# A change to a kernel

A Trainium2 kernel in raw Bass. Each change is traced through the code before it is run; then its result is given, and at the end why.

## The inputs

From the reference program:

~~~python
D_MODEL = 1024
BATCH = 1
SEQ = 1024
DEPTH = 2
DEC_BATCH = 8
DEC_SEQ = 8
PAST_LEN = 1024
PAGE_SIZE = 128
N_A_LAYERS = DEPTH // 2
N_B_LAYERS = DEPTH - N_A_LAYERS
N_HEADS = 16
HEAD_DIM = D_MODEL // N_HEADS
CONV_WIDTH = 3
D_FF = -(-8 * D_MODEL // (3 * 256)) * 256
PLE_DIM = 256
Q_BLOCK = 128
EPS = 1e-6
FORGET_BIAS_INIT = 3.0
kernel_name = "yoco_shortconv_forgetting_attn_step"
_drawn_inputs = setup_inputs
def setup_inputs(seed: int = 0) -> dict:
    key = jax.random.key(seed)
    ks = jax.random.split(key, 28)
    n_pages = PAST_LEN // PAGE_SIZE
    n_used = DEC_BATCH * n_pages
    n_pool = n_used + n_used // 4
    def nrm(k, shape, scale):
        return jax.random.normal(k, shape, jnp.float32) * scale
    return {
        'x_prompt': nrm(ks[0], (BATCH, SEQ, D_MODEL), 1.0),
        'x_sample': nrm(ks[1], (DEC_BATCH, DEC_SEQ, D_MODEL), 1.0),
        'state_conv': nrm(ks[2], (N_A_LAYERS, DEC_BATCH, CONV_WIDTH - 1, D_MODEL), 1.0),
        'cache_k': nrm(ks[3], (n_pool, PAGE_SIZE, N_HEADS, HEAD_DIM), 1.0),
        'cache_v': nrm(ks[4], (n_pool, PAGE_SIZE, N_HEADS, HEAD_DIM), 1.0),
        'cache_logf': jax.nn.log_sigmoid(FORGET_BIAS_INIT + nrm(ks[5], (n_pool, PAGE_SIZE, N_HEADS), 1.0)),
        'page_table': jax.random.permutation(ks[6], n_pool)[:n_used].reshape(DEC_BATCH, n_pages).astype(jnp.int32),
        'p_prompt': nrm(ks[7], (DEPTH, BATCH, SEQ, PLE_DIM), 1.0),
        'p_sample': nrm(ks[8], (DEPTH, DEC_BATCH, DEC_SEQ, PLE_DIM), 1.0),
        'norm_g': 1.0 + nrm(ks[9], (DEPTH, 4, D_MODEL), 0.02),
        'w_in': nrm(ks[10], (N_A_LAYERS, D_MODEL, 3 * D_MODEL), D_MODEL ** -0.5),
        'w_conv': nrm(ks[11], (N_A_LAYERS, CONV_WIDTH, D_MODEL), CONV_WIDTH ** -0.5),
        'w_out': nrm(ks[12], (N_A_LAYERS, D_MODEL, D_MODEL), D_MODEL ** -0.5),
        'g_kv': 1.0 + nrm(ks[13], (D_MODEL,), 0.02),
        'w_k': nrm(ks[14], (D_MODEL, D_MODEL), D_MODEL ** -0.5),
        'w_v': nrm(ks[15], (D_MODEL, D_MODEL), D_MODEL ** -0.5),
        'w_f': nrm(ks[16], (D_MODEL, N_HEADS), D_MODEL ** -0.5),
        'b_f': FORGET_BIAS_INIT + nrm(ks[17], (N_HEADS,), 0.1),
        'w_q': nrm(ks[18], (N_B_LAYERS, D_MODEL, D_MODEL), D_MODEL ** -0.5),
        'w_o': nrm(ks[19], (N_B_LAYERS, D_MODEL, D_MODEL), D_MODEL ** -0.5),
        'w_gate': nrm(ks[20], (DEPTH, D_MODEL, D_FF), D_MODEL ** -0.5),
        'w_up': nrm(ks[21], (DEPTH, D_MODEL, D_FF), D_MODEL ** -0.5),
        'w_down': nrm(ks[22], (DEPTH, D_FF, D_MODEL), D_FF ** -0.5),
        'w_ple': nrm(ks[23], (DEPTH, PLE_DIM, D_MODEL), PLE_DIM ** -0.5),
        'w_ple_gate': nrm(ks[24], (DEPTH, D_MODEL, D_MODEL), D_MODEL ** -0.5),
    }
def setup_inputs(seed=0):
    import zlib
    import numpy as np
    out = dict(_drawn_inputs(seed))
    spreads = {}
    factors = {'g_kv': 2.74}
    for name, (base, spread) in spreads.items():
        noise = np.random.default_rng([zlib.crc32(name.encode()), seed]).standard_normal(out[name].shape)
        drawn = base * np.exp(spread * noise) if base else spread * noise
        out[name] = __import__('jax').numpy.asarray(drawn.astype(out[name].dtype))
    for name, factor in factors.items():
        out[name] = (out[name] * factor).astype(out[name].dtype)
    return out
~~~

## The kernel

This version passes the check below. Parts that the changes do not touch are left out, as marked.

~~~python
from contextlib import ExitStack
import concourse.bass as bass
from concourse import mybir
F32 = mybir.dt.float32
F32R = mybir.dt.float32r
I32 = mybir.dt.int32
ALU = mybir.AluOpType
ACT = mybir.ActivationFunctionType
AX_X = mybir.AxisListType.X
ds = bass.ds
P = 128
D = 1024
C = D // P
SEQ = 1024
NB, NQ = 8, 8
NS = NB * NQ
T = SEQ + NS
H, DH = 16, 64
D_FF = 2816
PLE = 256
PAGE, NPG, POOL = 128, 8, 80
EPS = 1e-6
SCALE = DH ** -0.5
MASKED = -1e30
TILES = [(0, 384), (384, 384), (768, T - 768)]
NT = len(TILES)
# ... lines 27 to 33 stand in the diff
for _name, _ns, _nb in STAGES:
    SLAB0[_name], BLK0[_name] = _s, _b
    _s, _b = _s + _ns, _b + _nb
SLABS, BLKS = _s, _b
RAWS = 3
HLS = 2
ACCS = 2 * NT
# ... lines 41 to 45 left out
ROW_G, ROW_KV, ROW_CONV, ROW_STATE, NVEC = 0, 8, 9, 12, 28
REG = C * T * 4
B0 = 16640
A_H, A_XH, A_XL, A_Y, A_G = (B0 + i * REG for i in range(5))
A_RAW = B0 + 5 * REG
A_WH = A_RAW + RAWS * 4096
A_STG = A_WH + HLS * 4096
A_RB = A_STG + 8192
A_MISC = A_RB + 4352
def trunk(nc, ins, outs):
# ... lines 56 to 60 left out
    kT_dram = nc.dram_tensor("kT_scratch", [D, T], F32).ap()
    fsum_dram = nc.dram_tensor("fsum_scratch", [2, H, SEQ], F32R).ap()
    def sb(name, shape, dt, off):
        return nc.alloc_sbuf_tensor_at(name, shape, dt, offset=off)
    h = sb("h", [P, C, T], F32, A_H)
    xs_hi = sb("xs_hi", [P, C, T], F32R, A_XH)
# ... lines 67 to 73 stand in the diff
    w_lo = [sb(f"w_lo{i}", [P, 1024], F32R, A_RAW + 4096 * i) for i in range(RAWS)]
    bgate = sb("bgate", [P, C, T], F32, A_Y)
    mix_hi = sb("mix_hi", [P, C, T], F32R, A_Y)
    zconv = sb("zconv", [P, C, T], F32, A_G)
    mix_lo = sb("mix_lo", [P, C, T], F32R, A_G)
    NPAD = SEQ + 2
    cup = sb("cup", [P, NPAD + NB * (NQ + 2)], F32, A_STG)
# ... lines 81 to 85 left out
    rbB = sb("rbB", [P, T], F32, A_RB)
# ... lines 87 to 103 left out
    rows_out = [sb(f"rows_out{i}", [P, D], F32, A_STG + 4096 * i) for i in range(2)]
    off = A_MISC
    def misc(name, shape, dt=F32):
        nonlocal off
        n = 4
        for s in shape[1:]:
            n *= s
        t = sb(name, shape, dt, off)
        off += (n + 31) // 32 * 32
        assert off <= 229344
        return t
    vecT = misc("vecT", [P, C, NVEC])
    ident = misc("ident", [P, P])
    ones = misc("ones", [P, 1])
    eps_c = misc("eps_c", [P, 1])
    tok_dev = misc("tok_dev", [P, TOKS * NT])
    tok_inv = misc("tok_inv", [P, TOKS * NT])
    warm = misc("warm", [P, 5])
# ... lines 122 to 127 stand in the diff
    ident_r = sb("ident_r", [P, P], F32R, off + 1024)
    wf_raw = misc("wf_raw", [P, C, H])
    wf_hi = misc("wf_hi", [P, C, H], F32R)
    wf_lo = misc("wf_lo", [P, C, H], F32R)
    lf = misc("lf", [P, NTB, H])
    bf = misc("bf", [H, 1])
    ptab = misc("ptab", [1, NB * NPG], I32)
    segm = misc("segm", [H, NS])
    one16 = misc("one16", [H, 1])
    fsum_new = misc("fsum_new", [H, NS])
# ... lines 138 to 145 stand in the diff
    q_high = [sb(f"q_high{i}", [DH + 4, SEQ], F32R, A_XH + 16384 * i + 12288) for i in range(2)]
# ... lines 147 to 177 stand in the diff
    SSUM = {"n_ffn0": ssum, "n_kv": ssum_kv, "n_ffn1": ssum}
    PSQ = {"n_ffn0": psq, "n_kv": psq_kv, "n_ffn1": psq}
    with ExitStack() as ctx:
        psum = ctx.enter_context(nc.psum_tensor("psum", [P, 8, 512], F32))
        def sem(name):
            return ctx.enter_context(nc.semaphore(name))
        def acc(b, t):
            return psum[:, 3 * (b % 2) + t, 0:TILES[t][1]]
        raw_landed = [sem(f"raw_landed{i}") for i in range(RAWS)]
        hi_ready = sem("hi_ready")
        lo_ready = sem("lo_ready")
        slab_used = sem("slab_used")
        acc_ready = sem("acc_ready")
        acc_free = sem("acc_free")
# ... lines 192 to 196 left out
        tr_act, tr_dve = sem("tr_act"), sem("tr_dve")
        rows_stored = [sem(f"rows_stored{i}") for i in range(2)]
# ... lines 199 to 229 left out
        kT_stored = sem("kT_stored")
        wf_landed, wf_hi_s, wf_lo_s = sem("wf_landed"), sem("wf_hi_s"), sem("wf_lo_s")
        f_acc, f_z = sem("f_acc"), sem("f_z")
        f_act, f_step = sem("f_act"), sem("f_step")
        f_stored = sem("f_stored")
# ... lines 235 to 243 stand in the diff
        pt_ready, pt_act, pt_dve = sem("pt_ready"), sem("pt_act"), sem("pt_dve")
        pv_done, rinv_s, o_taken = sem("pv_done"), sem("rinv_s"), sem("o_taken")
# ... lines 246 to 248 left out
        kpage_landed = [sem(f"kpage_landed{i}") for i in range(NPG)]
        vpage_landed = [sem(f"vpage_landed{i}") for i in range(NPG)]
# ... lines 251 to 261 left out
        TR_X, TR_K, TR_V = 0, NTB, 2 * NTB
        ROWS0 = {TR_K: 0, TR_V: NTB - 8}
        QBS = (7, 6, 1, 0, 5, 4, 3, 2)
        NI = len(QBS)
# ... lines 266 to 275 left out
        S_AT = (0, 2, 4, 0, 1, 3, 0, 2)
# ... lines 277 to 284 left out
            return [(g, 0, nb)] if nb <= 4 else [(g, 0, 4), (g + 1, 4, nb - 4)]
        def groups_through(i):
# ... lines 287 to 292 stand in the diff
            if isinstance(b, int) and b == 0:
                return 13, 7, 6
# ... lines 295 to 327 left out
        def _(sp):
            def cols(w, c0, n=P, k=C):
                return w[:, ds(c0, n)].rearrange("(k p) n -> p k n", p=P)
            def load(n, src, k, width, i=None, per=0):
                slot = n % RAWS
                if n in (SLAB0["ffn0"] + 1, SLAB0["ffn1"] + 1) and i is None:
                    sp.wait_ge(acc_ready, ready(BLK0["out" if n < SLAB0["o"] else "o"] + 6, 2, True))
                elif i is not None:
                    sp.wait_ge(slab_used, i * per + n)
                elif n >= RAWS:
                    sp.wait_ge(slab_used, n)
                sp.dma_start(raw[slot][:, :].rearrange("p (k n) -> p k n", k=k), src)\
                    .then_inc(raw_landed[slot], 16)
            def plain(name, w, skip=0, take=C):
                for m in range(skip, take):
                    load(SLAB0[name] + m, cols(w, m * P), C, P)
# ... lines 344 to 368 left out
            def ple(layer):
                rows = w_ple[layer].rearrange("(k p) n -> p k n", p=P)
                for u in range(2):
                    load(SLAB0[f"pp{layer}"] + u, rows[:, :, u * 512:(u + 1) * 512], 2, 512)
                plain(f"pg{layer}", w_ple_gate[layer])
            ffn("ffn0", 0)
# ... lines 375 to 385 stand in the diff
                sp.dma_start(kpage[pg][:, :], k_pages[ds(page, 1)].rearrange("o t d -> (o t) d"))\
# ... lines 387 to 398 stand in the diff
                    sp.wait_ge(rows_stored[1], 16 * 5)
                if g >= 4:
                    for q in range((g - 4) * 6, min((g - 3) * 6, NB * NPG)):
                        page = sp.value_load(ptab[0:1, q:q + 1], min_val=0, max_val=POOL - 1)
                        sp.dma_start(lf_page[:, q, :], cache_logf[ds(page, 1)].rearrange("o t h -> (o t) h"))\
                            .then_inc(lfpage_landed, 16)
            sp.wait_ge(pv_done, NPAIRS)
            for pg in range(4, NPG):
                load_k(0, pg)
            with sp.Fori(1, NB) as b:
                for pg in range(NPG):
                    sp.wait_ge(kpage_used, b * NPG + (pg + 1 - NPG))
# ... lines 411 to 421 left out
        def _(pool):
# ... lines 423 to 425 left out
            for tb, (t0, n) in enumerate(TOKB):
                dst = x_nat[:, tb, :] if tb < 8 else xs_nat[:, :]
# ... lines 428 to 468 left out
            def store_rows(tr0, prompt, sample):
                for tb, (t0, n) in enumerate(TOKB):
                    pool.wait_ge(tr_act, tr0 + tb + 1)
                    pool.wait_ge(tr_dve, tr0 + tb + 1)
                    dst = prompt[t0:t0 + n, :] if tb < 8 else sample
                    r = ROWS0[tr0] + tb
                    pool.dma_start(dst, rows_out[r % 2][0:n, :]).then_inc(rows_stored[r % 2], 16)
            pool.wait_ge(acc_free, ACCS + NT * (BLK0["k"] + 8))
            pool.dma_start(kT_dram.rearrange("(c p) t -> p c t", p=P), y[:, :, :]).then_inc(kT_stored, 16)
            pool.wait_ge(f_step, 2)
            pool.dma_start(logf_prompt[0].rearrange("(b p) h -> p b h", p=P), lf[:, 0:8, :])\
                .then_inc(f_stored, 16)
            pool.dma_start(logf_sample.rearrange("b t h -> (b t) h"), lf[P - NS:P, 8, :]).then_inc(f_stored, 16)
# ... lines 482 to 485 left out
            mask(causal[:, :], [[-1, P]], 0, 1)
            pool.wait_ge(f_step, 7)
# ... lines 488 to 494 stand in the diff
                queries = qo[DH * hh:DH * hh + DH, mm, 0:SEQ]
                if g > 1:
                    pool.wait_ge(s_ready, NI * (g - 1))
                for half in range(2):
                    part = slice(DH * half, DH * half + DH)
                    pool.dma_start(k_hh[hh][part, :], keys).then_inc(head_landed[hh], 16)
                    pool.dma_start(q_hl[hh][part, :], queries).then_inc(head_landed[hh], 16)
                pool.dma_start(q_high[hh][0:DH, :], queries).then_inc(head_landed[hh], 16)
            def load_rows(g):
                for t, r in ((k_low, DH), (q_high, DH + 2)):
# ... lines 505 to 516 stand in the diff
                t0, n = TOKB[tb]
                pool.wait_ge(tr_act, TR_V + tb + 1)
                pool.wait_ge(tr_dve, TR_V + tb + 1)
                if tb < 8:
                    pool.dma_start(v_prompt[0, t0:t0 + n].rearrange("t h d -> t (h d)"), v_keys[:, tb, :])\
                        .then_inc(v_stored, 16)
                else:
                    pool.dma_start(v_sample.rearrange("b t h d -> (b t) (h d)"), rows_out[NTB % 2][0:n, :])\
                        .then_inc(rows_stored[NTB % 2], 16)
            load_head(0)
            pool.wait_ge(consts, 6)
            pool.wait_ge(fs_stored, 32)
# ... lines 529 to 534 stand in the diff
            low_parts(1)
            store_v(8)
            v_pages = cache_v.rearrange("n t h d -> n t (h d)")
            def load_v(b):
                for pg in range(NPG):
                    pool.wait_ge(spv_done, b * (NPG + 1) + (pg + 1))
                    page = pool.value_load(ptab[0:1, ds(b * NPG + pg, 1)], min_val=0, max_val=POOL - 1)
# ... lines 542 to 546 left out
            pool.memset(nexpand[:, :], 0.0).then_inc(consts, 1)
# ... lines 548 to 592 left out
        def _(act_e):
            A = nc.scalar.activation
            def hi(n, gain=None, i=None, per=0, multiplied=None):
                out, src = w_hi[n % HLS], raw[n % RAWS]
                if i is None:
                    act_e.wait_ge(raw_landed[n % RAWS], n // RAWS * 16 + 16)
                    if multiplied is None:
                        act_e.wait_ge(slab_used, n + 1)
                    else:
                        act_e.wait_ge(acc_ready, multiplied)
                else:
                    act_e.wait_ge(raw_landed[n % RAWS], i * (per // RAWS * 16) + (n // RAWS * 16 + 16))
                    act_e.wait_ge(slab_used, i * per + (n + 1))
                if gain is None:
                    A(out[:, :], src[:, :], ACT.Copy).then_inc(hi_ready, 1)
                else:
                    for c in range(C):
# ... lines 610 to 615 stand in the diff
            def block_squares(name, src, m, done, count):
                act_e.wait_ge(done, count)
                if m >= 3:
                    act_e.wait_ge(psq_added, PSQ0[name][1] + m - 2)
                dst = SSUM[name] if m == 0 else PSQ[name][m % 2]
                A(dst[:, :], src[:, m, :], ACT.Square).then_inc(psq_ready, 1)
# ... lines 622 to 628 left out
            def joint(name, y_, squares, post_row, pre_row, ffn_slab):
                b, n0, b0 = JOINT[name], SLAB0[name], BLK0[name]
                def take(m, t):
# ... lines 632 to 635 left out
                    dst = ssum if m == 0 else squares[m % 2]
# ... lines 637 to 639 left out
                def high(t, half):
                    t0, n = TILES[t]
                    act_e.wait_ge(h_dve, 6 * b + 2 * t + half + 1)
                    for c in range(4 * half, 4 * half + 4):
                        ins = A(xs_hi[:, c, t0:t0 + n], h[:, c, t0:t0 + n], ACT.Copy,
                                scale=vecT[:, c, pre_row:pre_row + 1])
# ... lines 646 to 719 left out
            def x_squares(t):
# ... lines 721 to 729 left out
                A(x_dev[:, 3 * t:3 * t + 3], x_sum[:, 3 * t:3 * t + 3], ACT.Sqrt, bias=eps_c[:, :], scale=1.0 / D)\
                    .then_inc(x_std, 1)
            def x_row_kept(t):
                t0, n = TILES[t]
                act_e.wait_ge(x_row, t + 1)
                A(rbB[:, t0:t0 + n], psum[:, 6 + t % 2, 0:n], ACT.Copy).then_inc(x_kept, 1)
            def row(tr0, tb, bank=None):
# ... lines 737 to 745 stand in the diff
            act_e.wait_ge(consts, 3)
            A(warm[:, 4:5], eps_c[:, :], ACT.Sqrt)
            for tb in range(3):
# ... lines 749 to 752 left out
            A(vecT[:, :, :].rearrange("p c n -> p (c n)"), psum[:, 6, 0:C * NVEC], ACT.Copy).then_inc(vec_done, 1)
# ... lines 754 to 778 left out
            def ffn(layer):
# ... lines 780 to 812 left out
                def last_gained(t):
                    t0, nn = TILES[t]
                    act_e.wait_ge(last_squared, NT * layer + t + 1)
                    A(y[:, C - 1, t0:t0 + nn], y[:, C - 1, t0:t0 + nn], ACT.Copy,
                      scale=vecT[:, C - 1, post_row:post_row + 1]).then_inc(y_gained, 1)
# ... lines 818 to 941 left out
            hi_run(SLAB0["k"] + 3, 5, ROW_KV)
            hi_run(SLAB0["q"], 1, ROW_G + 4)
            act_e.wait_ge(f_z, NT + 1)
            A(flog[:, :], fz[:, :], ACT.Abs).then_inc(f_act, 1)
            act_e.wait_ge(f_act, 1)
            A(flog[:, :], flog[:, :], ACT.Exp, scale=-1.0).then_inc(f_act, 1)
# ... lines 948 to 973 stand in the diff
                    act_e.wait_ge(pt_ready, groups_through(i - 2))
                A(prob[i % 2][:, 0:(QBS[i % NI] + 1) * P], s_view(i), ACT.Exp, bias=nmx[:, i % 4:i % 4 + 1],
                  accum_out=rsum[:, i % 16:i % 16 + 1]).then_inc(exp_done, 1)
            def take_probT(i):
                for g, kb, nb in groups(i):
                    if g % 2 == 0:
# ... lines 980 to 982 left out
                        A(probT[i % 4][:, kb:kb + nb, :], psum[:, 5, 0:nb * P].rearrange("p (c t) -> p c t", c=nb),
                          ACT.Copy).then_inc(pt_act, 1)
# ... lines 985 to 1015 left out
            def out_back(b):
                act_e.wait_ge(so_tr, b + 1)
                cols = ds(b * NQ + SEQ, NQ)
# ... lines 1019 to 1057 left out
        def _(dve):
# ... lines 1059 to 1061 left out
            def lo(n, gain=None, i=None, per=0):
                part_hi, part = w_hi[n % HLS], raw[n % RAWS]
                out = w_lo[n % RAWS]
                dve.wait_ge(hi_ready, n + 1 if i is None else i * per + (n + 1))
                if gain is None:
                    V.tensor_tensor(out[:, :], part[:, :], part_hi[:, :].bitcast(F32), ALU.subtract).then_inc(lo_ready, 1)
                else:
                    for c in range(C):
                        k = slice(c * P, (c + 1) * P)
# ... lines 1071 to 1076 stand in the diff
            def tile_ready(blk, t, last=False, two=False, second=0):
                dve.wait_ge(acc_ready, ready(blk, t, two, second))
                if last:
                    dve.sem_inc(slab_used, 1)
# ... lines 1081 to 1087 left out
            dve.sem_inc(acc_free, ACCS)
# ... lines 1089 to 1095 left out
            def x_low(t):
                t0, n = TILES[t]
                dve.wait_ge(tr_dve, 3 * t + 3)
                dve.wait_ge(xs_hi_ready, XS0["in"] + t + 1)
                for c in range(C):
                    ins = V.scalar_tensor_tensor(xs_lo[:, c, t0:t0 + n], h[:, c, t0:t0 + n], vecT[:, c, ROW_G:ROW_G + 1],
                                                 xs_hi[:, c, t0:t0 + n].bitcast(F32), ALU.mult, ALU.subtract)
                ins.then_inc(xs_ready, 1)
            def x_inverse(t):
                dve.wait_ge(x_std, t + 1)
                V.reciprocal(x_inv[:, 3 * t:3 * t + 3], x_dev[:, 3 * t:3 * t + 3]).then_inc(x_ready, 1)
            def row(tr0, tb, bank=None):
# ... lines 1108 to 1116 stand in the diff
            V.memset(x_sum[:, :], 0.0).then_inc(x_zero, 1)
            for tb in range(6):
                take_in(tb)
# ... lines 1120 to 1122 left out
            for tb in range(6, NTB):
# ... lines 1124 to 1131 left out
            with dve.Fori(0, C // 2) as i:
                for u in range(2):
                    m = i * 2 + u
                    mm = ds(m, 1)
# ... lines 1136 to 1140 left out
                    def after(k):
# ... lines 1142 to 1188 left out
                    dve.sem_inc(conv_step, 1)
                    after(CONV_STEPS - 1)
                    dve.sem_inc(conv_step, 1)
                    dve.wait_ge(z_hi, i * 2 + (u + 1))
                    V.tensor_tensor(f(mix_lo[:, mm, :]), f(zconv[:, mm, :]), f(mix_hi[:, mm, :]).bitcast(F32), ALU.subtract)\
                        .then_inc(mix_ready, 1)
            def plain(name, dst, gain_next, scale=None, gain=None, squares=None, after=None, skip=0,
                      scale_of=None):
                n0, b0 = SLAB0[name], BLK0[name]
                for m in range(C):
                    if m < skip or scale_of and m == skip:
# ... lines 1200 to 1206 stand in the diff
                            if t == 1:
                                lo_run(n0 + skip + 1, 1, gain)
                            scale_of(t)
                        tile_ready(b0 + m, t, t == NT - 1 and not (scale_of and m == 0))
                        if scale is None:
                            V.tensor_copy(dst[:, m, t0:t0 + n], acc(b0 + m, t)).then_inc(acc_free, 1)
                        else:
                            V.scalar_tensor_tensor(dst[:, m, t0:t0 + n], acc(b0 + m, t), scale, rbB[:, t0:t0 + n],
                                                   ALU.mult, ALU.mult).then_inc(acc_free, 1)
                    if squares and m > 1:
                        add_squares(squares, m - 1)
                    if after:
                        after(m)
                if squares:
                    add_squares(squares, C - 1)
# ... lines 1222 to 1525 left out
            for t, (t0, n) in enumerate(TILES):
                dve.wait_ge(f_acc, t + 1)
                V.tensor_tensor(fz[:, t0:t0 + n], psum[0:H, 6 + t % 2, 0:n], rbB[0:H, t0:t0 + n], ALU.mult).then_inc(f_z, 1)
            dve.wait_ge(f_z, NT)
            V.tensor_scalar(fz[:, :], fz[:, :], bf[:, 0:1], None, ALU.add).then_inc(f_z, 1)
            dve.wait_ge(f_act, 3)
            V.scalar_tensor_tensor(flog[:, :], fz[:, :], 0.0, flog[:, :], ALU.min, ALU.subtract)\
                .then_inc(f_step, 1)
            def key_row(m):
                if m == 0:
                    dve.wait_ge(f_tr, 1)
# ... lines 1537 to 1571 stand in the diff
            def take_probT(i):
                for g, kb, nb in groups(i):
                    if g % 2:
# ... lines 1575 to 1579 left out
            def inverse(g):
                dve.wait_ge(exp_done, NI * (g + 1))
                c = NI * (g % 2)
                V.reciprocal(rinv[:, c:c + NI, 0], rsum[:, c:c + NI]).then_inc(rinv_s, 1)
# ... lines 1584 to 1609 left out
            def queries(b, par):
                cols = ds(b * NQ + SEQ, NQ)
# ... lines 1612 to 1635 left out
            def out_back(b):
                dve.wait_ge(so_tr, b + 1)
                cols = ds(b * NQ + SEQ, NQ)
# ... lines 1639 to 1696 left out
        def _(pe):
            M = nc.tensor.matmul
# ... lines 1699 to 1702 left out
            def slab(n, i=None, per=0):
                pe.wait_ge(lo_ready, n + 1 if i is None else i * per + (n + 1))
            def weights(n, k):
                return w_hi[n % HLS][:, k], w_lo[n % RAWS][:, k]
            def tile_in_parts(blocks, xh, xl, xs0, t):
                t0, n = TILES[t]
                pe.wait_ge(xs_hi_ready, xs0 + t + 1)
                for out, sl in blocks:
                    for c in range(C):
                        wh, wl = weights(sl, slice(c * P, (c + 1) * P))
# ... lines 1713 to 1738 left out
            def transposes_in(tr0, src_of):
                for tb, (t0, n) in enumerate(TOKB):
                    g = tr0 + tb
                    if g >= 3:
                        pe.wait_ge(tr_act, g - 2)
                        pe.wait_ge(tr_dve, g - 2)
                    for half in range(2):
                        for c in range(4):
                            ins = src_of(tb, t0, n, half, c, 2 * (g % 3) + half)
                        ins.then_inc(tr_ready, 1)
# ... lines 1749 to 1829 left out
            def plain(name, xh, xl, xs0=None, after=None, start=0, stop=C, after_tile=None):
                for m in range(start, stop):
                    slab(SLAB0[name] + m)
                    block8(BLK0[name] + m, m, SLAB0[name] + m, xh, xl, xs0, after_tile)
                    if after:
                        after(m)
# ... lines 1836 to 1948 left out
            def ffn(layer):
# ... lines 1950 to 1987 left out
                def down(n, blk, chunks, par, last=False):
                    pe.wait_ge(hid_ready, chunks * NT + NT)
                    for s in range(2):
                        slab(n + s)
                        for m in range(4):
                            for t, (t0, nn) in enumerate(TILES):
                                pe.wait_ge(acc_free, blk * NT + ((4 * s + m) * NT + t + 1))
                                for c in range(2):
                                    wh, wl = weights(n + s, slice(c * 512 + m * P, c * 512 + (m + 1) * P))
# ... lines 1997 to 2006 left out
            def ple(layer):
                n0, b0 = SLAB0[f"pg{layer}"], BLK0[f"pg{layer}"]
                q = TOKS * layer + 2 * NT
                def embedded(m, t):
                    (t0, n), g = TILES[t], emb_item(layer, m, t)
                    pe.wait_ge(acc_free, g + 1)
                    for c in range(2):
                        wh, wl = weights(n0 - 2 + m // 4, slice(c * 512 + (m % 4) * P, c * 512 + (m % 4 + 1) * P))
# ... lines 2015 to 2039 left out
                for m in range(1, C):
                    slab(n0 + m)
                    for t, (t0, n) in enumerate(TILES):
                        g = gate_item(layer, m, t)
                        pe.wait_ge(acc_free, g + 1)
                        for c in range(C):
                            wh, wl = weights(n0 + m, slice(c * P, (c + 1) * P))
# ... lines 2047 to 2085 left out
            def out_of(src):
                def go(tb, t0, n, half, c, bank):
                    return nc.tensor.transpose(psum[0:n, bank, c * P:(c + 1) * P], src[:, 4 * half + c, t0:t0 + n],
                                               ident[:, :])
                return go
            def key_row(tb):
                g, (t0, n) = TR_K + tb, TOKB[tb]
                if tb == 0:
                    pe.wait_ge(f_step, 1)
# ... lines 2095 to 2097 left out
                    ins.then_inc(f_tr, 1)
                    pe.wait_ge(f_step, 2)
                pe.wait_ge(tr_act, g)
                pe.wait_ge(tr_dve, g)
                for half in range(2):
                    for c in range(4):
                        ins = out_of(y)(tb, t0, n, half, c, 6 + half)
                    ins.then_inc(tr_ready, 1)
# ... lines 2106 to 2117 stand in the diff
                    ins = nc.tensor.transpose(psum[0:H, 6 + tb // 4, (tb % 4) * P:(tb % 4 + 1) * P], lf[:, tb, :],
# ... lines 2119 to 2129 stand in the diff
                g, qb = i // NI, QBS[i % NI]
                hh, b = g % 2, S_AT[i % NI]
                if i % NI == 0:
                    pe.wait_ge(aug_landed[hh], 32 * (g // 2 + 1))
# ... lines 2134 to 2172 left out
            def spread(g):
                pe.wait_ge(rinv_s, g + 1)
                pe.wait_ge(pt_act, HEADG // 2 * (g + 1) + (1 if g < H - 1 else 0))
                for k in range(0, NI, 2):
                    for u in range(2):
                        qb = QBS[k + u]
# ... lines 2179 to 2186 stand in the diff
                transpose_probs(i)
                if i % 2 == 0 and i:
# ... lines 2189 to 2193 left out
            pe.sem_inc(st_ready, 3)
            pe.sem_inc(spv_done, NPG + 1)
# ... lines 2196 to 2335 left out
    arrays, ins, outs = {}, [], []
# ... lines 2337 to 2345 left out
~~~

## The check

Each version is built for the chip and then run in the instruction-level simulator with its race detector on. The run must end, and the outputs must be finite and agree with the reference within bounds. A version can fail by a data race, a semaphore race, a deadlock, NaN or inf, wrong values, a read of memory that it has not written, or a refusal by the build. The simulator fills memory that was never written with NaN and refuses most reads of bytes that still belong to an earlier tile.

## Change 1, to the kernel above

~~~diff
--- before.py
+++ after.py
@@ -27,7 +27,7 @@
 TOKB = [(128 * i, 128) for i in range(8)] + [(SEQ, NS)]
 NTB = len(TOKB)
 STAGES = [("in", 24, 24), ("out", 8, 8), ("ffn0", 66, 132), ("pp0", 2, 8), ("pg0", 8, 8),
-          ("k", 8, 8), ("q", 8, 8), ("v", 8, 8), ("o", 8, 8), ("ffn1", 66, 132), ("pp1", 2, 8),
+          ("k", 8, 8), ("q", 8, 8), ("v", 24, 6), ("o", 8, 8), ("ffn1", 66, 132), ("pp1", 2, 8),
           ("pg1", 8, 8)]
 SLAB0, BLK0 = {}, {}
 _s = _b = 0
@@ -67,7 +67,6 @@
     xs_lo = sb("xs_lo", [P, C, T], F32R, A_XL)
     y_mix = sb("y_mix", [P, C, T], F32, A_XH)
     y = sb("y", [P, C, T], F32, A_Y)
-    vT = sb("vT", [P, C, T], F32, A_Y)
     qo = sb("qo", [P, C, T], F32, A_G)
     raw = [sb(f"raw{i}", [P, 1024], F32, A_RAW + 4096 * i) for i in range(RAWS)]
     w_hi = [sb(f"w_hi{i}", [P, 1024], F32R, A_WH + 4096 * i) for i in range(HLS)]
@@ -122,6 +121,7 @@
     x_sum = misc("x_sum", [P, NTB])
     x_dev = misc("x_dev", [P, NTB])
     x_inv = misc("x_inv", [P, NTB])
+    v_inv = misc("v_inv", [P, NTB])
     convT = misc("convT", [P, C, 2 + 2 * NB])
     causal = sb("causal", [P, P], F32, off)
     causal_r = sb("causal_r", [P, P], F32R, off + 512)
@@ -138,8 +138,9 @@
     conv_rows = sb("conv_rows", [2 + 2 * NB, D], F32, A_STG)
     fz = sb("fz", [H, T], F32, A_G + 6 * T * 4)
     flog = sb("flog", [H, T], F32, A_G + 7 * T * 4)
-    k_raw = sb("k_raw", [P, SEQ], F32, A_RAW + 4096)
-    q_raw = sb("q_raw", [P, SEQ], F32, A_WH + 4096)
+    raw_first = sb("raw_first", [P, SEQ], F32, A_XL + 4736)
+    raw_next = sb("raw_next", [P, SEQ], F32, A_RAW)
+    aug = sb("aug", [P, SEQ], F32, A_RB)
     k_hh = [sb(f"k_hh{i}", [P, SEQ], F32R, A_XH + 16384 * i) for i in range(2)]
     k_low = [sb(f"k_low{i}", [DH + 4, SEQ], F32R, A_XH + 16384 * i + 4096) for i in range(2)]
     q_hl = [sb(f"q_hl{i}", [P, SEQ], F32R, A_XH + 16384 * i + 8192) for i in range(2)]
@@ -147,31 +148,31 @@
     fsum = sb("fsum", [H, SEQ], F32, A_STG)
     fsum_hi = sb("fsum_hi", [H, SEQ], F32R, A_STG + 4096)
     fsum_lo = sb("fsum_lo", [H, SEQ], F32R, A_STG)
-    prob = [sb(f"prob{i}", [P, SEQ], F32, A_Y + 4736 + 4096 * i) for i in range(2)]
+    prob = [sb(f"prob{i}", [P, SEQ], F32, A_XL + 4736 + 4096 * i) for i in range(2)]
     probT = [sb(f"probT{i}", [P, 8, P], F32, off) for i, off in
-             enumerate((A_Y, A_Y + 12928, A_Y + 17024, A_Y + 29792))]
-    v_keys = sb("v_keys", [P, 8, D], F32, A_XL)
-    nmx = sb("nmx", [P, 8], F32, A_Y + 4608)
-    rsum = sb("rsum", [P, 2 * 8], F32, A_Y + 4096)
-    rinv = sb("rinv", [P, 2 * 8, 1], F32, A_Y + 4160)
-    rinv_row = sb("rinv_row", [P, 512], F32, A_XL + 32768)
+             enumerate((A_XL, A_XL + 12928, A_XL + 17024, A_XL + 29792))]
+    v_keys = sb("v_keys", [P, 8, D], F32, A_Y)
+    nmx = sb("nmx", [P, 8], F32, A_XL + 4608)
+    rsum = sb("rsum", [P, 2 * 8], F32, A_XL + 4096)
+    rinv = sb("rinv", [P, 2 * 8, 1], F32, A_XL + 4160)
+    rinv_row = sb("rinv_row", [P, 512], F32, A_Y + 32768)
     NK = NPG * PAGE
     kT = [sb(f"kT{i}", [P, C, 512], F32, A_XH + 16384 * i) for i in range(2)]
-    v_page = sb("v_page", [P, NPG, D], F32, A_XL)
-    sprob = sb("sprob", [P, NK + NS], F32, A_Y)
+    v_page = sb("v_page", [P, NPG, D], F32, A_Y)
+    sprob = sb("sprob", [P, NK + NS], F32, A_XL)
     o_rows = sb("o_rows", [P, 2 * P], F32, A_STG + 2560)
-    sstat = sb("sstat", [P, 8], F32, A_Y + 4704)
+    sstat = sb("sstat", [P, 8], F32, A_STG + 3584)
     kpage = [sb(f"kpage{i}", [P, D], F32, off) for i, off in
-             enumerate([A_RAW, A_RAW + 8192, A_WH, A_RB] + [A_Y + 4736 + 4096 * i for i in range(4)])]
-    k_newT = sb("k_newT", [P, C, NS], F32, A_Y + 21120)
+             enumerate([A_RAW + 4096, A_RAW + 8192, A_WH, A_RB] + [A_XL + 4736 + 4096 * i for i in range(4)])]
+    k_newT = sb("k_newT", [P, C, NS], F32, A_XL + 21120)
     lf_page = sb("lf_page", [P, NB * NPG, H], F32, A_STG + 4096)
-    nexpand = sb("nexpand", [H, P], F32, A_Y + 23680)
-    qsel = sb("qsel", [NQ, P], F32, A_Y + 24192)
-    wmask = sb("wmask", [NQ, 120], F32, A_Y + 24704)
-    cum_new = [sb(f"cum_new{i}", [H, NS], F32, A_Y + 25184 + 256 * i) for i in range(2)]
-    v_new = sb("v_new", [NS, D], F32, A_Y + 25696)
-    sprobT = sb("sprobT", [P, NPG + 1, P], F32, A_Y + 29792)
-    cum = sb("cum", [H, NK], F32, A_RAW + 4096)
+    nexpand = sb("nexpand", [H, P], F32, A_XL + 23680)
+    qsel = sb("qsel", [NQ, P], F32, A_XL + 24192)
+    wmask = sb("wmask", [NQ, 120], F32, A_XL + 24704)
+    cum_new = [sb(f"cum_new{i}", [H, NS], F32, A_XL + 25184 + 256 * i) for i in range(2)]
+    v_new = sb("v_new", [NS, D], F32, A_XL + 25696)
+    sprobT = sb("sprobT", [P, NPG + 1, P], F32, A_XL + 29792)
+    cum = sb("cum", [H, NK], F32, A_RAW)
     lf_pageT = sb("lf_pageT", [H, NK], F32, A_WH + 4096)
     QW = 32
     qdiag = [sb(f"qdiag{i}", [P, C, QW], F32, A_STG + 512 + 1024 * i) for i in range(2)]
@@ -235,9 +236,10 @@
         f_tr = sem("f_tr")
         fs_stored = sem("fs_stored")
         v_stored = sem("v_stored")
+        v_col, v_col_kept = sem("v_col"), sem("v_col_kept")
         aug_one, mask_ready = sem("aug_one"), sem("mask_ready")
         head_landed = [sem(f"head_landed{i}") for i in range(2)]
-        head_raw_landed = sem("head_raw_landed")
+        head_raw_landed = [sem(f"head_raw_landed{i}") for i in range(2)]
         aug_landed = [sem(f"aug_landed{i}") for i in range(2)]
         low_split = sem("low_split")
         s_ready, s_max, exp_done = sem("s_ready"), sem("s_max"), sem("exp_done")
@@ -287,6 +289,16 @@
             return groups(i)[-1][0] + 1
         def o_view(u, qb):
             return psum[DH * u:DH * u + DH, 7, P * (qb // 2):P * (qb // 2) + P]
+        V_PASSES, V_UNITS = 3, 6
+        V0 = SLAB0["v"]
+        V_END = NT * (BLK0["v"] + 6)
+        def v_unit_ready(tb, half):
+            return NT * BLK0["v"] + 2 * tb + half + 1
+        def v_slab_used(s):
+            return HLS + V0 + s + 1
+        V_FIRST_CHUNKS = 2 * C + 4
+        def head_raw(g):
+            return raw_next if g else raw_first
         def ready(blk, t, two=False, second=0):
             return blk * NT + (2 * t + second + 1 if two else second * NT + t + 1)
         def st_before(b):
@@ -375,11 +387,12 @@
             ple(0)
             plain("k", w_k)
             plain("q", w_q[0])
-            plain("v", w_v)
+            for k in range(V_PASSES * C):
+                load(V0 + k, w_v[(k % C) * P:(k % C + 1) * P, :].rearrange("p (o n) -> p o n", o=1), 1, D)
             sp.dma_start(ptab[:, :], page_table.rearrange("(o b) n -> o (b n)", o=1)).then_inc(tab_landed, 16)
             sp.wait_ge(tab_landed, 16)
-            sp.wait_ge(acc_ready, NT * (BLK0["v"] + 8))
             sp.wait_ge(kT_stored, 16)
+            sp.wait_ge(slab_used, v_slab_used(V_FIRST_CHUNKS - 1))
             k_pages = cache_k.rearrange("n t h d -> n t (h d)")
             def load_k(b, pg):
                 page = sp.value_load(ptab[0:1, ds(b * NPG + pg, 1)], min_val=0, max_val=POOL - 1)
@@ -387,12 +400,14 @@
                     .then_inc(kpage_landed[pg], 16)
             for g in range(H):
                 hh, mm = g % 2, g // 2
-                if g:
+                if g == 1:
+                    sp.wait_ge(acc_ready, V_END)
+                elif g:
                     sp.wait_ge(low_split, 2 * g)
-                sp.dma_start(k_raw[0:DH, :], kT_dram[DH * g:DH * g + DH, 0:SEQ]).then_inc(head_raw_landed, 16)
-                sp.dma_start(q_raw[DH:P, :], qo[DH * hh:DH * hh + DH, mm, 0:SEQ]).then_inc(head_raw_landed, 16)
+                sp.dma_start(head_raw(g)[0:DH, :], kT_dram[DH * g:DH * g + DH, 0:SEQ]).then_inc(head_raw_landed[hh], 16)
+                sp.dma_start(head_raw(g)[DH:P, :], qo[DH * hh:DH * hh + DH, mm, 0:SEQ]).then_inc(head_raw_landed[hh], 16)
                 if g == 2:
-                    sp.wait_ge(acc_free, ACCS + NT * (BLK0["v"] + 8))
+                    sp.wait_ge(acc_free, ACCS + V_END)
                     for pg in range(4):
                         load_k(0, pg)
                 if g == 4:
@@ -488,7 +503,7 @@
             pool.dma_start(fsum_dram[0], fsum_hi[:, :]).then_inc(fs_stored, 16)
             pool.dma_start(fsum_dram[1], fsum_lo[:, :]).then_inc(fs_stored, 16)
             pool.wait_ge(kT_stored, 16)
-            pool.wait_ge(acc_ready, NT * (BLK0["v"] + 8))
+            pool.wait_ge(slab_used, v_slab_used(V_FIRST_CHUNKS - 1))
             def load_head(g):
                 hh, mm = g % 2, g // 2
                 keys = kT_dram[DH * g:DH * g + DH, 0:SEQ]
@@ -505,12 +520,12 @@
                     pool.dma_start(t[g % 2][r:r + 2, :], fsum_dram[:, g, :]).then_inc(aug_landed[g % 2], 16)
             def low_parts(g):
                 hh = g % 2
-                pool.wait_ge(head_raw_landed, 32 * (g + 1))
+                pool.wait_ge(head_raw_landed[hh], 32 * (g // 2 + 1))
                 pool.wait_ge(head_landed[hh], 80 * (g // 2 + 1))
-                nc.gpsimd.tensor_tensor(k_low[hh][0:DH, :], k_raw[0:DH, :], k_hh[hh][0:DH, :].bitcast(F32), ALU.subtract)\
+                nc.gpsimd.tensor_tensor(k_low[hh][0:DH, :], head_raw(g)[0:DH, :], k_hh[hh][0:DH, :].bitcast(F32), ALU.subtract)\
                     .then_inc(low_split, 1)
                 pool.wait_ge(low_split, 2 * g + 1)
-                nc.gpsimd.tensor_tensor(q_hl[hh][DH:P, :], q_raw[DH:P, :], q_hl[hh][DH:P, :].bitcast(F32), ALU.subtract)\
+                nc.gpsimd.tensor_tensor(q_hl[hh][DH:P, :], head_raw(g)[DH:P, :], q_hl[hh][DH:P, :].bitcast(F32), ALU.subtract)\
                     .then_inc(low_split, 1)
                 pool.wait_ge(low_split, 2 * g + 2)
             def store_v(tb):
@@ -529,6 +544,7 @@
             pool.wait_ge(aug_one, 3)
             load_rows(0)
             low_parts(0)
+            pool.wait_ge(acc_ready, V_END)
             load_head(1)
             pool.wait_ge(aug_one, 5)
             load_rows(1)
@@ -610,6 +626,12 @@
                         ins = A(out[:, c * P:(c + 1) * P], src[:, c * P:(c + 1) * P], ACT.Copy,
                                 scale=vecT[:, c, gain:gain + 1])
                     ins.then_inc(hi_ready, 1)
+            def hi_v(s):
+                n = V0 + s
+                act_e.wait_ge(raw_landed[n % RAWS], n // RAWS * 16 + 16)
+                act_e.wait_ge(slab_used, n + 1)
+                A(w_hi[n % HLS][:, :], raw[n % RAWS][:, :], ACT.Copy, scale=vecT[:, s % C, ROW_KV:ROW_KV + 1])\
+                    .then_inc(hi_ready, 1)
             def hi_run(n, count, gain=None):
                 for j in range(n, n + count):
                     hi(j, gain)
@@ -737,9 +759,6 @@
                 g, r, n = tr0 + tb, ROWS0[tr0] + tb, TOKB[tb][1]
                 bank = 2 * (g % 3) if bank is None else bank
                 act_e.wait_ge(tr_ready, 2 * g + 1)
-                if tr0 == TR_V and tb < 8:
-                    A(v_keys[:, tb, 0:512], psum[:, bank, :], ACT.Copy).then_inc(tr_act, 1)
-                    return
                 if r >= 2:
                     act_e.wait_ge(rows_stored[r % 2], 16 * (r // 2))
                 A(rows_out[r % 2][0:n, 0:512], psum[0:n, bank, :], ACT.Copy).then_inc(tr_act, 1)
@@ -948,26 +967,51 @@
             act_e.wait_ge(f_act, 2)
             A(flog[:, :], flog[:, :], ACT.Ln, bias=ones[0:H, :]).then_inc(f_act, 1)
             for m in range(C):
-                hi_run(SLAB0["q"] + m + 1, 1, ROW_G + 4 if m < C - 1 else ROW_KV)
+                if m < C - 1:
+                    hi_run(SLAB0["q"] + m + 1, 1, ROW_G + 4)
+                else:
+                    hi_v(0)
                 row(TR_K, m, 6)
             row(TR_K, 8, 6)
-            hi_run(SLAB0["v"] + 1, 3, ROW_KV)
+            for s in range(1, 4):
+                hi_v(s)
             act_e.wait_ge(f_step, 6)
             act_e.wait_ge(rows_stored[1], 16 * 4)
             A(fsum_hi[:, :], fsum[:, :], ACT.Copy).then_inc(f_act, 1)
-            hi_run(SLAB0["v"] + 4, 4, ROW_KV)
-            act_e.wait_ge(acc_free, ACCS + NT * (BLK0["v"] + 8))
-            act_e.wait_ge(aug_one, 1)
-            for hh in range(2):
-                A(k_low[hh][DH:DH + 4, :], k_raw[DH:DH + 4, :], ACT.Copy).then_inc(aug_one, 1)
-                A(q_high[hh][DH:DH + 4, :], k_raw[DH:DH + 4, :], ACT.Copy, scale=-1.0).then_inc(aug_one, 1)
+            for s in range(4, 7):
+                hi_v(s)
+            act_e.wait_ge(v_col, 1)
+            A(v_inv[:, :], psum[:, 7, 0:NTB], ACT.Copy).then_inc(v_col_kept, 1)
             act_e.wait_ge(consts, 6)
             A(causal_r[:, :], causal[:, :], ACT.Copy).then_inc(mask_ready, 1)
             A(ident_r[:, :], ident[:, :], ACT.Copy).then_inc(mask_ready, 1)
-            for tb in range(NTB):
-                if tb == 8:
+            hi_v(7)
+            hi_v(8)
+            def aug_rows(hh):
+                A(k_low[hh][DH:DH + 4, :], aug[DH:DH + 4, :], ACT.Copy).then_inc(aug_one, 1)
+                A(q_high[hh][DH:DH + 4, :], aug[DH:DH + 4, :], ACT.Copy, scale=-1.0).then_inc(aug_one, 1)
+            def value_row(tb):
+                n, k = TOKB[tb][1], 2 * tb % V_UNITS
+                act_e.wait_ge(acc_ready, v_unit_ready(tb, 0))
+                if tb < 8:
+                    dst = v_keys[:, tb, 0:512]
+                else:
                     act_e.wait_ge(fs_stored, 32)
-                row(TR_V, tb)
+                    act_e.wait_ge(rows_stored[1], 16 * 4)
+                    dst = rows_out[1][0:n, 0:512]
+                A(dst, psum[0:n, k, :], ACT.Copy, scale=v_inv[0:n, tb:tb + 1]).then_inc(tr_act, 1)
+            act_e.wait_ge(kT_stored, 16)
+            act_e.wait_ge(v_col_kept, 1)
+            for p in range(V_PASSES):
+                for tb in range(3 * p, 3 * p + 3):
+                    value_row(tb)
+                for s in range(C * p + C + 1, min(C * p + 2 * C + 1, V_PASSES * C)):
+                    hi_v(s)
+                    if s == V_FIRST_CHUNKS + 1:
+                        act_e.wait_ge(aug_one, 1)
+                        aug_rows(0)
+            act_e.wait_ge(acc_ready, V_END)
+            aug_rows(1)
             def exps(i):
                 act_e.wait_ge(s_max, i + 1)
                 if i >= 2:
@@ -1071,6 +1115,11 @@
                         ins = V.scalar_tensor_tensor(out[:, k], part[:, k], vecT[:, c, gain:gain + 1],
                                                      part_hi[:, k].bitcast(F32), ALU.mult, ALU.subtract)
                     ins.then_inc(lo_ready, 1)
+            def lo_v(s):
+                n = V0 + s
+                dve.wait_ge(hi_ready, n + 1)
+                V.scalar_tensor_tensor(w_lo[n % RAWS][:, :], raw[n % RAWS][:, :], vecT[:, s % C, ROW_KV:ROW_KV + 1],
+                                       w_hi[n % HLS][:, :].bitcast(F32), ALU.mult, ALU.subtract).then_inc(lo_ready, 1)
             def lo_run(n, count, gain=None):
                 for j in range(n, n + count):
                     lo(j, gain)
@@ -1108,9 +1157,6 @@
                 g, r, n = tr0 + tb, ROWS0[tr0] + tb, TOKB[tb][1]
                 bank = 2 * (g % 3) + 1 if bank is None else bank
                 dve.wait_ge(tr_ready, 2 * g + 2)
-                if tr0 == TR_V and tb < 8:
-                    V.tensor_copy(v_keys[:, tb, 512:D], psum[:, bank, :]).then_inc(tr_dve, 1)
-                    return
                 if r >= 2:
                     dve.wait_ge(rows_stored[r % 2], 16 * (r // 2))
                 V.tensor_copy(rows_out[r % 2][0:n, 512:D], psum[0:n, bank, :]).then_inc(tr_dve, 1)
@@ -1200,7 +1246,9 @@
                         pass
                     elif m < C - 1:
                         lo_run(n0 + m + 1, 1, gain)
-                    elif gain_next != "none":
+                    elif gain_next == "v":
+                        lo_v(0)
+                    else:
                         lo_run(n0 + m + 1, 1, gain_next)
                     for t, (t0, n) in enumerate(TILES):
                         if scale_of and m == 0:
@@ -1537,35 +1585,54 @@
                     V.tensor_copy(lf[:, :, :], psum[:, 6, 0:NTB * H].rearrange("p (b n) -> p b n", b=NTB))\
                         .then_inc(f_step, 1)
                 row(TR_K, m, 7)
-            plain("q", qo, ROW_KV, scale=SCALE, gain=ROW_G + 4, after=key_row)
+            plain("q", qo, "v", scale=SCALE, gain=ROW_G + 4, after=key_row)
             row(TR_K, 8, 7)
             V.memset(segm[:, :], 1.0).then_inc(f_step, 1)
             V.memset(one16[:, :], 1.0).then_inc(f_step, 1)
             dve.wait_ge(f_step, 4)
             V.memset(segm[:, :].rearrange("p (b t) -> p b t", b=NB)[:, :, 0:1], 0.0).then_inc(f_step, 1)
             dve.wait_ge(kT_stored, 16)
-            def forget_sums(m):
-                if m == 1:
-                    dve.wait_ge(f_tr, 3)
-                    dve.wait_ge(f_step, 5)
-                    dve.wait_ge(rows_stored[0], 16 * 5)
-                    V.tensor_tensor_scan(fsum[:, :], one16[:, :].broadcast_to([H, SEQ]),
-                                         psum[0:H, 6:8, :].rearrange("p a b -> p (a b)"), 0.0,
-                                         ALU.mult, ALU.add).then_inc(f_step, 1)
-                elif m == 4:
-                    dve.wait_ge(f_act, 4)
-                    V.tensor_tensor(fsum_lo[:, :], fsum[:, :], fsum_hi[:, :].bitcast(F32), ALU.subtract)\
-                        .then_inc(f_step, 1)
-                    dve.wait_ge(f_tr, 4)
-                    V.tensor_tensor_scan(fsum_new[:, :], segm[:, :], psum[0:H, 6, P - NS:P], 0.0, ALU.mult, ALU.add)\
-                        .then_inc(f_step, 1)
-                elif m == 6:
-                    V.memset(k_raw[DH:DH + 4, :], 1.0).then_inc(aug_one, 1)
-            plain("v", vT, "none", scale=1.0, gain=ROW_KV, after=forget_sums)
-            for tb in range(NTB):
-                if tb == 8:
+            lo_v(1)
+            lo_v(2)
+            dve.wait_ge(f_tr, 3)
+            dve.wait_ge(f_step, 5)
+            dve.wait_ge(rows_stored[0], 16 * 5)
+            V.tensor_tensor_scan(fsum[:, :], one16[:, :].broadcast_to([H, SEQ]),
+                                 psum[0:H, 6:8, :].rearrange("p a b -> p (a b)"), 0.0,
+                                 ALU.mult, ALU.add).then_inc(f_step, 1)
+            for s in range(3, 6):
+                lo_v(s)
+            dve.wait_ge(f_act, 4)
+            V.tensor_tensor(fsum_lo[:, :], fsum[:, :], fsum_hi[:, :].bitcast(F32), ALU.subtract).then_inc(f_step, 1)
+            dve.wait_ge(f_tr, 4)
+            V.tensor_tensor_scan(fsum_new[:, :], segm[:, :], psum[0:H, 6, P - NS:P], 0.0, ALU.mult, ALU.add)\
+                .then_inc(f_step, 1)
+            lo_v(6)
+            dve.wait_ge(v_col, 1)
+            V.memset(aug[DH:DH + 4, :], 1.0).then_inc(aug_one, 1)
+            lo_v(7)
+            lo_v(8)
+            def value_row(tb):
+                n, k = TOKB[tb][1], 2 * tb % V_UNITS + 1
+                dve.wait_ge(acc_ready, v_unit_ready(tb, 1))
+                if tb % 3 == 2:
+                    dve.sem_inc(slab_used, 1)
+                if tb < 8:
+                    dst = v_keys[:, tb, 512:D]
+                else:
                     dve.wait_ge(fs_stored, 32)
-                row(TR_V, tb)
+                    dve.wait_ge(rows_stored[1], 16 * 4)
+                    dst = rows_out[1][0:n, 512:D]
+                V.tensor_scalar(dst, psum[0:n, k, :], v_inv[0:n, tb:tb + 1], None, ALU.mult).then_inc(tr_dve, 1)
+            dve.wait_ge(v_col_kept, 1)
+            for p in range(V_PASSES):
+                for tb in range(3 * p, 3 * p + 3):
+                    value_row(tb)
+                for s in range(C * p + C + 1, min(C * p + 2 * C + 1, V_PASSES * C)):
+                    lo_v(s)
+            dve.wait_ge(tr_act, TR_V + NTB)
+            dve.wait_ge(tr_dve, TR_V + NTB)
+            dve.sem_inc(acc_free, V_PASSES * V_UNITS)
             def maxes(i):
                 dve.wait_ge(s_ready, i + 1)
                 V.reduce_max(nmx[:, i % 4:i % 4 + 1], s_view(i), AX_X, negate=True).then_inc(s_max, 1)
@@ -2106,12 +2173,7 @@
             pe.wait_ge(acc_free, ACCS + NT * (BLK0["k"] + 8))
             plain("q", xs_hi, xs_lo, after=key_row)
             key_row(8)
-            def forget_rows(m):
-                if m == 3:
-                    pe.wait_ge(f_step, 6)
-                    nc.tensor.transpose(psum[0:H, 6, 0:P], lf[:, 8, :], ident[:, :]).then_inc(f_tr, 1)
-                if m:
-                    return
+            def forget_rows():
                 pe.wait_ge(tr_act, TR_V)
                 pe.wait_ge(tr_dve, TR_V)
                 for tb in range(8):
@@ -2119,11 +2181,39 @@
                                               ident[:, :])
                     if tb % 4 == 3:
                         ins.then_inc(f_tr, 1)
-            plain("v", xs_hi, xs_lo, after=forget_rows)
-            pe.wait_ge(acc_free, ACCS + NT * (BLK0["v"] + 8))
-            transposes_in(TR_V, out_of(vT))
-            pe.wait_ge(tr_act, TR_V + NTB)
-            pe.wait_ge(tr_dve, TR_V + NTB)
+            def inverse_columns():
+                pe.wait_ge(f_step, 6)
+                nc.tensor.transpose(psum[0:H, 6, 0:P], lf[:, 8, :], ident[:, :]).then_inc(f_tr, 1)
+                for tb in range(NTB):
+                    t0, n = TOKB[tb]
+                    ins = M(psum[0:n, 7, tb:tb + 1], rbB[0:1, t0:t0 + n], ones[0:1, 0:1], start=True, stop=True)
+                ins.then_inc(v_col, 1)
+            for p in range(V_PASSES):
+                for c in range(C):
+                    s = C * p + c
+                    slab(V0 + s)
+                    wh, wl = w_hi[(V0 + s) % HLS], w_lo[(V0 + s) % RAWS]
+                    for tb in range(3 * p, 3 * p + 3):
+                        t0, n = TOKB[tb]
+                        xh, xl = xs_hi[:, c, t0:t0 + n], xs_lo[:, c, t0:t0 + n]
+                        for half in range(2):
+                            k = 2 * (tb - 3 * p) + half
+                            cols = slice(512 * half, 512 * half + 512)
+                            if c == 0 and p == 0:
+                                pe.wait_ge(acc_free, NT * BLK0["v"] + k + 1)
+                            elif c == 0:
+                                pe.wait_ge((tr_act, tr_dve)[half], TR_V + tb - 2)
+                            M(psum[0:n, k, :], xh, wh[:, cols], start=c == 0, stop=False)
+                            M(psum[0:n, k, :], xh, wl[:, cols], start=False, stop=False)
+                            ins = M(psum[0:n, k, :], xl, wh[:, cols], start=False, stop=c == C - 1)
+                            if c == C - 1:
+                                ins.then_inc(acc_ready, 1)
+                    if c < C - 1:
+                        ins.then_inc(slab_used, 1)
+                    if s == 0:
+                        forget_rows()
+                    elif s == 4:
+                        inverse_columns()
             pe.wait_ge(mask_ready, 2)
             pe.wait_ge(f_step, 8)
             def scores(i):
@@ -2179,8 +2269,14 @@
                         ins = M(psum[DH * u:DH * u + DH, 5, P * (qb // 2):P * (qb // 2) + P],
                                 rinv[:, NI * (g % 2) + k + u, :].broadcast_to([P, DH]), ident[:, :], start=True, stop=True)
                 ins.then_inc(rinv_spread, 1)
+            pe.wait_ge(tr_act, TR_V + NTB - 2)
+            pe.wait_ge(tr_dve, TR_V + NTB - 2)
             scores(0)
+            pe.wait_ge(tr_act, TR_V + NTB - 1)
+            pe.wait_ge(tr_dve, TR_V + NTB - 1)
             scores(1)
+            pe.wait_ge(tr_act, TR_V + NTB)
+            pe.wait_ge(tr_dve, TR_V + NTB)
             for i in range(NITEMS):
                 if i + 2 < NITEMS:
                     scores(i + 2)
~~~

### Trace

1. Hunks in order.
 - STAGES: "v" goes from 8 slabs and 8 blocks to 24 and 6.
 - Buffers: `vT` goes; `v_inv` joins misc; `raw_first`, `raw_next`, `aug` replace `k_raw`, `q_raw`. prob, probT, nmx, rsum, rinv, sprob and the sample tensors move to A_XL. `v_keys`, `v_page`, `rinv_row` move to A_Y. `sstat` moves to A_STG+3584, and `kpage[0]` and `cum` swap raw slots.
 - Semaphores: `v_col`, `v_col_kept`; `head_raw_landed` is split by parity. Helpers are added.
 - SP: 24 row chunks of `w_v`; head loads start earlier.
 - Pool: head 0 starts earlier, head 1 after V_END.
 - ACT and DVE: `hi_v`, `lo_v`, `value_row`, `aug_rows`; the TR_V branch of `row` goes.
 - PE: token-major V in three passes over banks 0 to 5, inverse columns in bank 7, staged waits before scores.

2. Space. A_MISC = 223744, limit 229344, room 5600. Misc without tok_dev and tok_inv: 896+512+32+32+32+256 (four [P,9] at 64)+576+1536+576+32+256+256+32+256 = 5280. That leaves 320 for two tok tensors, 160 each, so TOKS*NT may reach 40. TOKS is in left-out lines; its uses (`2 * NT` plus a few) suggest about 9 or 10, 128 each, total 5536. This probably fits. `causal`, `causal_r`, `ident_r` cover exactly the 1536 bytes of wf_*, so `v_inv` does not shift them onto `lf`.

3. Numbering. SLAB0: k 108, q 116, v 124, o 148, ffn1 156. BLK0["v"] = 24+8+132+8+8+8+8 = 196, even, so unit k of pass 0 is acc item 588+k, in bank k. The waits `NT * BLK0["v"] + k + 1` give 589 to 594; 594 = 6+588, all of q evacuated. Later blocks keep parity. Slabs shift by 16: `w_hi` parity is kept and `n % RAWS` shifts, but counts use `n // RAWS` over all slabs from 0.

4. Does the V product compute the right thing? Chunk c is rows c*128 of w_v, `[P,1,1024]`, and the gain is `vecT[:, s % C, ROW_KV...]`. `M(psum[0:n,k,:], xh, wh[:, cols])` gives n tokens by 512 columns, exactly one bank. Start is at c==0, stop at c==7. Groups sit in separate banks, so the skill's PSUM page finds no lost written bits. `lo_v` computes raw*gain-hi in place over its own slot.

5. Inverse columns. `M(psum[0:n,7,tb:tb+1], rbB[0:1,...], ones[0:1,0:1])` turns the row into per-token columns. Nine starts in one bank: per the Trainium skill's PSUM page, `first_mm` clears bits, not data, and nothing accumulates afterwards. Column 8, partitions 64 to 127, is not written here, yet ACT copies all 128. Is it unwritten memory? key_row wrote bank 7, columns 0 to 511, on all partitions for tb 0 to 7, so it holds finite old data, and `v_inv[0:n, ...]` never uses it for tb=8. Bank 7's fsum reader is closed by `pe.wait_ge(f_step, 6)`.

6. Start-up deadlock? PE s=0 needs lo_v(0), done in q's m=7; then forget_rows raises f_tr to 3. DVE does lo_v(1), lo_v(2): hi_v(2) needs slab 0 used, incremented by PE before forget_rows. Then the scan gives f_step 6. ACT has done hi_v(3), which needs slab 1, then passes f_step 6 and copies fsum_hi. DVE's lo_v(3..5) needs hi_v(5), which needs slab 3 used, which needs lo_v(3). PE s=4 meets f_step 6 and raises f_tr 4 and v_col. hi_v(6) needs slab 4; hi_v(8) needs slab 6, hence lo_v(6), which DVE issues. No cycle.

7. Pass boundary. Pass 0, s=7: acc_ready rises to 588+6. DVE at tb=2 waits `v_unit_ready(2,1)` = 594 and increments slab_used for s=7. hi_v(9) needs that, and ACT asks after its three rows. PE s=8 writes banks 0/1 after tr_act/tr_dve 19, banks 4/5 after 21. Could its slab increment overtake DVE's? It sits on the last matmul, after tr_dve >= 21, which follows DVE's sem_inc. Middle: chunks 9 to 16, then 17 to 23. Last: V_END = 606 = v_unit_ready(8,1). ACT reads even banks and DVE odd, so no shared bank.

8. Early writes over xs_hi/xs_lo. `v_slab_used(19)` = 2+124+20 = 146: s=19 is c=3 of the last pass, so c=0..3 (bytes 0 to 17408) are dead. `raw_first` is 4736 to 8832 in A_XL; head 0 buffers are 0 to 16384 in A_XH. Both lie inside. ACT's `aug_rows(0)` comes after hi_v(21), which waited 124+22 = 146, the same bound. Head 1 (16384 to 32768) waits V_END on ACT and Pool.

9. Aug. rbB partitions 64 to 67 are overwritten after v_col, so after PE's last rbB read; q's DVE reads are earlier, their acc_free having been waited by PE. aug_one: 1 memset, 3 after head 0, 5 after head 1. Pool waits 3 and 5 before `load_rows`, so row DMAs land over the finished ones. `kpage[3]` in A_RB comes at g==2 behind low_split 4, which follows aug_one 5.

10. Head raw. g=0 uses raw_first; g=1 goes to A_RAW after V_END, when all slabs are dead; g=2 waits low_split 4. Counts per parity are 32*(g//2+1), with 32 from SP per head. qo is complete, since PE waited acc_free 594 before any V slab finished.

11. v_keys in A_Y over y: ACT and DVE both wait kT_stored, and PE's key transposes were waited through TR_V. tb=8: rows_out[1] over fsum_hi waits fs_stored 32 and rows_stored[1] 64 (r=1,3,5,7). Pool stores fsum before its slab wait, so no cycle.

12. End. DVE adds 18 to acc_free after both row counters reach 27: 6+606, what SP waits. scores(0) at S_AT 0 waits 25 (tb 6, banks 0/1 read); scores(1) at 2 waits 26; the rest waits 27. raw_first under prob[0] needs scores to follow low_split; that wait lies in left-out lines, which the change does not touch.

13. Moved sample tensors keep the same offsets inside the region: sprobT ends at 34400, rinv_row at 34816. sstat is 3584 to 3616, after o_rows' end at 3584 and before lf_page at 4096. cum shares slot 0 with raw_next as before it shared with k_raw. Guards before the o-stage loads and the o split are left out; so are any other callers of `plain` with "none" and any later user of tr_ready, which loses 18 increments. ROWS0 names only TR_K and TR_V, so no later `row` call depends on it.

14. Weighing: no printed line yields a fault. The riskiest new access is the head 0 load into xs memory while V is still multiplying; `wait_ge(slab_used, v_slab_used(V_FIRST_CHUNKS - 1))` closes it. Remaining risk is in unseen guards after attention, where A_Y and A_XL exchanged roles and raw slots shifted. The forecast is a pass.

Verdict before the run: it passes the check (chance of passing: 80 in 100).

### Result

The version passed the check. It also gave the right result on a Trainium2 chip.

## Why change 1 passed

A near version failed with a semaphore race:

~~~text
SemaphoreRace: SP (I-481) increments semaphore 202:head_raw_landed from 32 to 48 and is not ordered after Pool (I-1996)'s wait for it >= 32, which can be met by SP (I-478) (incremented it to 16), SP (I-479) (incremented it to 32) and also by SP (I-479) (incremented it to 32) and this update: on hardware the wait may pass after either.
~~~

From that version to this one:

~~~diff
--- before.py
+++ after.py
@@ -162,5 +162,5 @@
     sprob = sb("sprob", [P, NK + NS], F32, A_XL)
     o_rows = sb("o_rows", [P, 2 * P], F32, A_STG + 2560)
-    sstat = sb("sstat", [P, 8], F32, A_XL + 4704)
+    sstat = sb("sstat", [P, 8], F32, A_STG + 3584)
     kpage = [sb(f"kpage{i}", [P, D], F32, off) for i, off in
              enumerate([A_RAW + 4096, A_RAW + 8192, A_WH, A_RB] + [A_XL + 4736 + 4096 * i for i in range(4)])]
@@ -240,5 +240,5 @@
         aug_one, mask_ready = sem("aug_one"), sem("mask_ready")
         head_landed = [sem(f"head_landed{i}") for i in range(2)]
-        head_raw_landed = sem("head_raw_landed")
+        head_raw_landed = [sem(f"head_raw_landed{i}") for i in range(2)]
         aug_landed = [sem(f"aug_landed{i}") for i in range(2)]
         low_split = sem("low_split")
@@ -405,6 +405,6 @@
                 elif g:
                     sp.wait_ge(low_split, 2 * g)
-                sp.dma_start(head_raw(g)[0:DH, :], kT_dram[DH * g:DH * g + DH, 0:SEQ]).then_inc(head_raw_landed, 16)
-                sp.dma_start(head_raw(g)[DH:P, :], qo[DH * hh:DH * hh + DH, mm, 0:SEQ]).then_inc(head_raw_landed, 16)
+                sp.dma_start(head_raw(g)[0:DH, :], kT_dram[DH * g:DH * g + DH, 0:SEQ]).then_inc(head_raw_landed[hh], 16)
+                sp.dma_start(head_raw(g)[DH:P, :], qo[DH * hh:DH * hh + DH, mm, 0:SEQ]).then_inc(head_raw_landed[hh], 16)
                 if g == 2:
                     sp.wait_ge(acc_free, ACCS + V_END)
@@ -521,5 +521,5 @@
             def low_parts(g):
                 hh = g % 2
-                pool.wait_ge(head_raw_landed, 32 * (g + 1))
+                pool.wait_ge(head_raw_landed[hh], 32 * (g // 2 + 1))
                 pool.wait_ge(head_landed[hh], 80 * (g // 2 + 1))
                 nc.gpsimd.tensor_tensor(k_low[hh][0:DH, :], head_raw(g)[0:DH, :], k_hh[hh][0:DH, :].bitcast(F32), ALU.subtract)\
~~~

The easiest place to break is the count behind the raw head loads. The new order lets head 1 load without waiting for head 0's split: `if g == 1:` SP does only `sp.wait_ge(acc_ready, V_END)`. In the earlier kernel every later head waited `low_split`, so one `head_raw_landed` was safe.

The near version kept one semaphore. Pool's first wait there was for 32. I-478 and I-479, likely head 0's two loads, bring it to 16 and 32. I-481, likely head 1's first load, takes it to 48 with nothing ordering it after that wait or after the increments that the wait counted. The message says the wait may then be met with that update's help. The Trainium skill's DMA page gives the hardware reason: DMAs sharing a semaphore can fill each other's count through early engine completions, so Pool could subtract from bytes not yet landed.

The diff from the near version also moves `sstat` to `A_STG + 3584`; the message does not concern that line. Here the increments go to `head_raw_landed[hh]`, and Pool waits `32 * (g // 2 + 1)`. Head 0 alone fills 32 of parity 0, head 1 alone 32 of parity 1. Head 2 adds to parity 0 only after `low_split` reaches 4, and head 3 to parity 1 only after 6. Pool has by then passed the earlier waits of both parities. The rule comes from the message and the DMA page; the order comes from the code.

The trace in hindsight. The forecast was right. Step 10 came nearest to the decision: it recorded 32 per head and parity and that "g=2 waits low_split 4". It never asked whether head 1 could feed head 0's count, so the risk was closed by figures and not by an argument. Step 12 left `raw_first` under `prob[0]` to unseen lines, and step 13 did the same for the guards of the o stage and any other uses of "none". Step 2 guessed at TOKS. The build and the simulator run settle the space sum and show no fault on those paths; the separate chip run gave the right result.

To carry over. When a change lets the next slot's DMA start before the previous slot's consumer has passed its wait and before the loads that the wait counts have landed, check that the two loads do not increment one semaphore. If they do, a cumulative count does not say whose bytes have landed.
